# A change to a kernel

A Trainium2 kernel in raw Bass. Each change is traced through the code before it is run; then its result is given, and at the end why.

## The inputs

From the reference program:

~~~python
D_MODEL = 1024
BATCH = 1
SEQ = 256
DEPTH = 2
N_MIXERS = 2
N_HEADS = 16
HEAD_DIM = D_MODEL // N_HEADS
BLOCK_Q = 128
POOL_WINDOWS = (2, 4, 8, 16)
N_POOL_GROUPS = len(POOL_WINDOWS)
POOL_GROUP = D_MODEL // N_POOL_GROUPS
D_FF = 2816
PLE_DIM = 256
EPS = 1e-6
N_MIXERS_2 = 3
HEAD_DIM_2 = 64
N_HEADS_2 = D_MODEL // HEAD_DIM_2
D_FF_2 = 4 * D_MODEL
ROPE_THETA = 10000.0
NORM_EPS = 1e-6
NEG_INF = -1e30
NSA_KV_GROUPS = 4
NSA_CMP_LEN = 32
NSA_CMP_STRIDE = 16
NSA_CMP_HIDDEN = 4 * HEAD_DIM_2
NSA_SEL_LEN = 64
NSA_TOP_N = 16
NSA_WINDOW = 512
NSA_SEL_QBLOCK = 32
NSA_FORCE_BONUS = 1000.0
FOX_QBLOCK = 128
SWA_KV_HEADS = 2
SWA_WINDOW = 128
BAND_QBLOCK = 128
N_LAYERS_A = len(range(0, DEPTH, N_MIXERS_2))
N_LAYERS_B = len(range(1, DEPTH, N_MIXERS_2))
N_LAYERS_C = len(range(2, DEPTH, N_MIXERS_2))
_drawn_inputs = setup_inputs
def setup_inputs(seed=0):
    out = dict(first_inputs(seed))
    for name, value in second_inputs(seed + 1).items():
        if name != "x":
            out[name + "_2"] = value
    return out
def setup_inputs(seed=0):
    import zlib
    import numpy as np
    out = dict(_drawn_inputs(seed))
    spreads = {}
    factors = {'q_norm': 4.208, 'k_norm': 4.619, 'norm_ple': 5.321}
    for name, (base, spread) in spreads.items():
        noise = np.random.default_rng([zlib.crc32(name.encode()), seed]).standard_normal(out[name].shape)
        drawn = base * np.exp(spread * noise) if base else spread * noise
        out[name] = jnp.asarray(drawn.astype(out[name].dtype))
    for name, factor in factors.items():
        out[name] = (out[name] * factor).astype(out[name].dtype)
    return out
~~~

## The kernel

This version passes the check below. Parts that the changes do not touch are left out, as marked.

~~~python
from contextlib import ExitStack
import numpy as np
import concourse.bass as bass
from concourse import mybir
P = 128
TOKENS, DM = 256, 1024
TT = TOKENS // P
KC = DM // P
HEADS, DH = 16, 64
PAIRS = HEADS // 2
SLOT_HEAD = (0, 2, 1, 3)
PAIRED_HALVES = [(0, False), (2, True), (3, True), (1, False), (2, False), (0, True), (3, False), (1, True)]
GROUPS = 4
HG = HEADS // GROUPS
# ... lines 15 to 41 left out
for _name, _n in [("ident", P), ("after_neg", P), ("ones_neg", P), ("ones", P),
                  ("mask", 2 * P), ("cmp_mask", TT * CPAD),
                  ("cmp_valid", TT), ("head_block", HG), ("pick", HEADS)]:
# ... lines 45 to 63 left out
GATES = 5888
# ... lines 65 to 69 left out
NSA_ROUND = [("slc", 0), ("win", 0), ("cmp", None), ("slc", 1), ("win", 1)]
NSA_JOBS = 4 * len(NSA_ROUND)
def nsa_job(n):
    i, thread = divmod(n, 2)
    br, pair = NSA_ROUND[i % len(NSA_ROUND)]
    return thread, 2 * (i // len(NSA_ROUND)) + thread, br, pair
POST = ("nsa", "fox", "mlp")
class Signal:
    def __init__(self, nc, ctx, name, free=0):
        self.sem = ctx.enter_context(nc.semaphore(name))
        self.free = free
        self.seen = {}
    def due(self, who, step=1, turn=None):
        v = self.seen.get(who, 0 if who == "pe" else self.free) + step
        self.seen[who] = v
        if turn is not None:
            v = v + turn.i * turn.each[self]
        return self.sem, v
# ... lines 88 to 90 left out
def network_kernel(nc, stream, x_in, consts_in, cols_in, p_in, count_in, table_in, out):
    f32, f32r = mybir.dt.float32, mybir.dt.float32r
    ALU, ACT, AX = mybir.AluOpType, mybir.ActivationFunctionType, mybir.AxisListType
# ... lines 94 to 102 left out
    with ctx:
# ... lines 104 to 107 left out
        X = sb("X", KC * TOKENS)
# ... lines 109 to 118 left out
        ps = ctx.enter_context(nc.psum_tensor("ps", [P, 8 * 512], f32))
        def bank(b, a=0, n=512):
            return ps[:, b * 512 + a:b * 512 + a + n]
# ... lines 122 to 146 left out
        def two_banks(b):
            return ps[:, b * 512:(b + 2) * 512].rearrange("p (r x) -> p r x", r=2)
# ... lines 149 to 154 left out
        FORGET, PICK = hid_hi[:, 512:512 + TOKENS], hid_hi[:, 768:768 + HEADS]
        HEADS_1 = at(2048, 512)
        def K(name, a=0, n=None):
            o, m = CONST[name]
            return const[:, o + a:o + a + (m - a if n is None else n)]
# ... lines 160 to 162 left out
        def xs(c, n=1):
            return X[:, c * TOKENS:(c + n) * TOKENS]
# ... lines 165 to 185 left out
        ident = K("ident")
# ... lines 187 to 191 left out
        nmax, rsum, coefs = stat[:, 80:96], stat[:, 96:112], stat[:, 112:128]
        cq = stat[:, 128:160]
        def S(name, free=0):
            return Signal(nc, ctx, name, free)
        cols_in_done, const_in, x_in_done = S("cols_in_done"), S("const_in"), [S(f"x_in_done{i}") for i in range(4)]
        piece_in, piece_hi, piece_lo = [S(f"piece_in{k}") for k in range(KC + 4)], S("piece_hi"), S("piece_lo")
        row_in, out_done = S("row_in"), S("out_done")
        raw_in = [S(f"raw_in{r}") for r in range(RAW)]
        hi_done, lo_done, unit_used = S("hi_done"), S("lo_done"), S("unit_used")
        x_ready, normed, squares_ready = S("x_ready"), S("normed"), S("squares_ready")
        copied_act, copied_dve, turned = S("copied_act"), S("copied_dve"), S("turned")
        post_rstd, rows_copied = S("post_rstd"), S("rows_copied")
        squares_added, sums_full = S("squares_added"), S("sums_full")
        var_ready, rstd_ready, rstd_full, rstd_read = S("var_ready"), S("rstd_ready"), S("rstd_full"), S("rstd_read")
        hT_full, hT_hi_done, hT_ready = S("hT_full"), S("hT_hi_done"), S("hT_ready")
        gu_full, scaled, silu_done, second_scaled = S("gu_full"), S("scaled"), S("silu_done"), S("second_scaled")
        rows_ready, rows_turned = S("rows_ready"), S("rows_turned")
        hid_ready, hid_hi_done, hid_split = S("hid_ready"), S("hid_hi_done"), S("hid_split")
        acc_full = S("acc_full")
        proj_full, proj_free = S("proj_full"), [S("proj_free0", 3), S("proj_free1", 3)]
        p_hi_done, p_ready, sg_ready = S("p_hi_done"), S("p_ready"), S("sg_ready")
        u_hi_done, pool_full, pooled = S("u_hi_done"), S("pool_full"), S("pooled")
        sq_ready, ssq_ready, rstdq_ready, qn_ready = S("sq_ready"), S("ssq_ready"), S("rstdq_ready"), S("qn_ready")
        qk_full, tr_act, tr_dve = S("qk_full"), S("tr_act"), S("tr_dve")
# ... lines 216 to 221 stand in the diff
        cos_done, rot_full, rope_done, dup_full, dup_act, taken, nsa_v = (
            S("cos_done"), S("rot_full"), S("rope_done"), S("dup_full"), S("dup_act"), S("taken"), S("nsa_v"))
        gate_exp, gates_turned, hid_exp, masks_ready = S("gate_exp"), S("gates_turned"), S("hid_exp"), S("masks_ready")
        gatesT_ready, hidT_full, hidcV_ready, hid_cmp = S("gatesT_ready"), S("hidT_full"), S("hidcV_ready"), S("hid_cmp")
        gates_ready, win_tmp, win_hi, win_ready = S("gates_ready"), S("win_tmp"), S("win_hi"), S("win_ready")
        hidc_ready, cmp_full, cmp_kv = S("hidc_ready"), S("cmp_full"), S("cmp_kv")
        c_taken, forget_hi, forget_split = S("c_taken"), S("forget_hi"), S("forget_split")
        fl_soft, c_full, c_ready = S("fl_soft"), S("c_full"), S("c_ready")
        qk_taken, v_taken = S("qk_taken"), S("v_taken")
        aside_done = S("aside_done")
        act_step, dve_step, pool_step, odd_done = S("act_step"), S("dve_step"), S("pool_step"), S("odd_done")
        split = {"act": 0, "dve": 0}
        blocks_done = {"pe": 0, "act": 0, "dve": 0}
        def all_of(who, sigs, n):
            for s in sigs:
                s.due(who, n)
        block = ctx.enter_context(nc.Block())
        @block.sync
        def _(sp):
            view = stream.rearrange("(n r) p c -> n r p c", r=RAW)
            def first(r):
                sp.dma_start(raw[:, r * UNIT:(r + 1) * UNIT], view[0, r]).then_inc(raw_in[r].sem, 16)
# ... lines 244 to 266 left out
        def _(pe):
# ... lines 268 to 362 left out
            def spread(b):
                pe.wait_ge(*rstd_ready.due(me))
                for tok in range(TT):
                    mm = nc.tensor.matmul(bank(b, TOKENS + tok * P, P), rstd[:, tok:tok + 1].broadcast_to((P, P)), ident, start=True, stop=True, skip_group_check=True)
                mm.then_inc(rstd_full.sem, 1)
            def sums(s):
# ... lines 369 to 374 left out
                for tok in range(TT):
                    mm = nc.tensor.matmul(bank(7, tok * P, P), at(SQUARES + tok * P, P), K("ones"), start=tok == 0, stop=True, skip_group_check=True)
# ... lines 377 to 491 left out
            def stick(s, u0):
# ... lines 493 to 499 left out
                def scores(g):
# ... lines 501 to 504 left out
                    for s, later in PAIRED_HALVES:
                        h = HG * g + SLOT_HEAD[s]
# ... lines 507 to 515 left out
                def after(g):
# ... lines 517 to 520 left out
                    for b in range(2):
                        nc.tensor.matmul(bank(b), K("after_neg"), nA[:, b * 512:(b + 1) * 512], start=True, stop=False, skip_group_check=True)
                        for s in (2 * b, 2 * b + 1):
                            nc.tensor.matmul(A(0, s, P, P), K("ones_neg"), nB[:, s * P:(s + 1) * P], start=False, stop=True, skip_group_check=True)
                    nc.tensor.matmul(bank(2), K("after_neg"), nB, start=True, stop=True).then_inc(after_full.sem, 1)
# ... lines 526 to 529 left out
                def weighted(g):
# ... lines 531 to 534 left out
                    for pair in range(HG // 2):
                        for tile in range(TT):
                            for j in (2 * pair, 2 * pair + 1):
                                h, s = HG * g + j, SLOT_HEAD[j]
# ... lines 539 to 599 left out
            def fox(s, u0):
# ... lines 601 to 633 left out
                def forget_columns():
                    pe.wait_ge(*c_ready.due(me))
                    for tok in range(TT):
                        mm = nc.tensor.transpose(bank(3, tok * HEADS, HEADS), MINUS_C[0:HEADS, tok * P:(tok + 1) * P], ident[0:HEADS, 0:HEADS])
                    mm.then_inc(c_full.sem, 1)
                def scores(g):
# ... lines 640 to 642 left out
                    for s in range(HG):
                        h = HG * g + SLOT_HEAD[s]
                        pick = PICK[:, h:h + 1].broadcast_to((P, P))
                        nc.tensor.matmul(A(0, s, 0, 256), pick, FORGET, start=s % 2 == 0, stop=False, skip_group_check=True)
                        nc.tensor.matmul(bank(2, s * P, P), pick, FORGET[:, 0:P], start=s == 0, stop=False, skip_group_check=True)
                    for s, first in PAIRED_HALVES:
                        h = HG * g + SLOT_HEAD[s]
# ... lines 650 to 658 left out
                def transposed(g):
                    pe.wait_ge(*pB_ready.due(me))
                    pe.wait_ge(*pA_ready.due(me))
                    for s in range(HG):
# ... lines 663 to 667 left out
                def weighted(g):
# ... lines 669 to 676 left out
                    for pair in range(HG // 2):
                        for tile in range(TT):
                            for j in (2 * pair, 2 * pair + 1):
                                h, s = HG * g + j, SLOT_HEAD[j]
# ... lines 681 to 720 left out
            def group_of(h):
                return h // (2 * HG) * 2 + h % 2
# ... lines 723 to 725 left out
            def nsa(s, u0):
                heads_before = hT_ready.seen[me] + KC
                def q_of(h, a):
                    return arena[rows_of(h), QT + (h // (2 * HG) * HG + h % HG // 2 * 2 + h // HG % 2) * TOKENS + a:][:, 0:P]
                def k_of(br, h, n):
                    return arena[rows_of(h), KT + (0 if br == "slc" else 512) + h // (2 * HG) * TOKENS:][:, 0:n]
                def v_of(br, h, tok):
                    return at(NSA_KV + (0 if br == "slc" else 512) + tok * 256 + group_of(h) * DH, DH)
# ... lines 734 to 789 left out
                def scores(n):
                    thread, g, br, pair = nsa_job(n)
                    a = 2 * thread
                    pe.wait_ge(rope_done.sem, {0: 3, 1: 4, 2: 5, 3: 5, 4: 5, 5: 6, 6: 6}.get(n // 2, 7))
                    if br == "cmp":
                        pe.wait_ge(cmp_kv.sem, 1)
                        for qt in range(TT):
                            for j in range(HG):
                                mm = nc.tensor.matmul(bank(a + j % 2, (qt * 2 + j // 2) * CPAD, CPAD), q_of(HG * g + j, qt * P), cmp_keys(HG * g + j), start=True, stop=True, skip_group_check=True)
# ... lines 799 to 802 left out
                    h = HG * g + 2 * pair
                    for r in range(2):
                        nc.tensor.matmul(bank(a + r, 0, 256), q_of(h + r, P), k_of(br, h + r, 256), start=True, stop=False, skip_group_check=True)
                    for r in range(2):
                        nc.tensor.matmul(bank(a + r, 256, P), q_of(h + r, 0), k_of(br, h + r, P), start=False, stop=False, skip_group_check=True)
                    mask = MASK_M.unsqueeze(1).broadcast_to((P, 2, P))
# ... lines 809 to 811 left out
                def transposed(n):
                    thread, g, br, pair = nsa_job(n)
                    a = 2 * thread
                    eA, eB = exps(n)
                    pe.wait_ge(*pA_ready.due(me))
                    if br == "cmp":
                        for qt in range(TT):
                            mm = nc.tensor.transpose(bank(a, 256 + qt * P, P), eA[:, qt * P:(qt + 1) * P], ident)
                    else:
                        pe.wait_ge(*pB_ready.due(me))
                        for r in range(2):
                            nc.tensor.transpose(bank(a, r * 256, P), eB[:, r * P:(r + 1) * P], ident)
# ... lines 824 to 826 left out
                def weighted(n, then=None):
                    thread, g, br, pair = nsa_job(n)
                    step = 2 * (n // 10) + pair
# ... lines 830 to 833 left out
                    pe.wait_ge(nsa_v.sem, 1 if br == "slc" else 2)
                    if step:
                        pe.wait_ge(hT_ready.sem, heads_before + step)
# ... lines 837 to 840 left out
                    for r in range(2):
                        h = HG * g + 2 * pair + r
                        rows = slice(DH * r, DH * r + DH)
                        nc.tensor.matmul(ps[rows, o:o + TOKENS], v_of(br, h, 0), tA[:, r * 256:(r + 1) * 256], start=br == "slc" and thread == 0, stop=False, skip_group_check=True)
                        nc.tensor.matmul(ps[rows, o + P:o + TOKENS], v_of(br, h, 1), tB[:, r * P:(r + 1) * P], start=False, stop=False, skip_group_check=True)
# ... lines 846 to 911 left out
                pe.wait_ge(gates_ready.sem, 1)
# ... lines 913 to 1002 left out
        def _(act):
# ... lines 1004 to 1015 left out
            def step(ins):
                ins.then_inc(act_step.sem, 1)
                act.wait_ge(*act_step.due(me))
# ... lines 1019 to 1042 left out
            def norm_rows(end, ahead, kind):
                split_to(end + ahead)
                for b in (0, 2, 1, 3):
# ... lines 1046 to 1049 left out
                    nc.scalar.activation(at(SQUARES + b * 512, 512), out_of(kind, b), ACT.Square, accum_out=row_squares[:, b:b + 1]).then_inc(squares_ready.sem, 1)
# ... lines 1051 to 1118 left out
            def stick(s, u0):
# ... lines 1120 to 1131 left out
                def logs(n):
# ... lines 1133 to 1137 left out
                    step(nc.scalar.activation(b, LOGW[n][1], ACT.Abs))
                    nc.scalar.activation(a, a, ACT.Exp, scale=-1.0)
                    step(nc.scalar.activation(b, b, ACT.Exp, scale=-1.0))
                    nc.scalar.activation(a, a, ACT.Ln, bias=1.0)
                    nc.scalar.activation(b, b, ACT.Ln, bias=1.0).then_inc(l_ready.sem, 1)
                def weights(n):
                    act.wait_ge(*warg_ready.due(me))
                    nc.scalar.activation(LOGW[n][0], LOGW[n][0], ACT.Exp)
                    nc.scalar.activation(LOGW[n][1], LOGW[n][1], ACT.Exp).then_inc(w_raw.sem, 1)
# ... lines 1147 to 1190 left out
            def fox(s, u0):
# ... lines 1192 to 1194 left out
                step(nc.scalar.activation(LOG1P, LOGF, ACT.Abs))
                step(nc.scalar.activation(LOG1P, LOG1P, ACT.Exp, scale=-1.0))
                nc.scalar.activation(LOG1P, LOG1P, ACT.Ln, bias=1.0).then_inc(l_ready.sem, 1)
                nc.scalar.activation(PICK, K("pick"), ACT.Copy)
# ... lines 1199 to 1205 left out
                def exponentials():
                    act.wait_ge(*max_ready.due(me))
                    for s in range(HG):
                        for qt in range(TT):
                            e = at(s * 256, 256) if qt else at(1024 + s * P, P)
                            c, to = qt * HG + s, qt * HG + SLOT_HEAD[s]
                            ins = nc.scalar.activation(e, e, ACT.Exp, bias=nmax[:, c:c + 1], accum_out=rsum[:, to:to + 1])
                    ins.then_inc(p_done.sem, 1)
# ... lines 1214 to 1247 left out
                exponentials()
                split_to(u0 + 19)
                copy_transposed()
                heads_high(3)
            def nsa(s, u0):
                def copy_duplicates(kv):
                    for b in range(2):
                        act.wait_ge(*dup_full.due(me))
                        src = bank(4 + b).rearrange("p (g t) -> p g t", g=2)
                        dst = at(NSA_DUP + kv * 1024 + b * 512, 512).rearrange("p (g t) -> p g t", g=2)
                        nc.scalar.activation(dst[0:DH], src[0:DH], ACT.Copy)
                        nc.scalar.activation(dst[DH:P, :, 0:TOKENS - 1], src[DH:P, :, 1:TOKENS], ACT.Copy).then_inc(dup_act.sem, 1)
                def windows_high(kv):
                    if kv:
                        act.wait_ge(unit_used.sem, u0 + 9)
                    else:
                        act.wait_ge(*win_tmp.due(me))
                    nc.scalar.activation(hid_hi[:, 0:NWIN * 16], at(NSA_WIN + kv * 16 * NWIN, NWIN * 16), ACT.Copy).then_inc(win_hi.sem, 1)
                def values(branch, used, b):
                    act.wait_ge(unit_used.sem, used)
                    for tok in range(TT):
                        ins = nc.scalar.activation(at(NSA_KV + branch * 512 + tok * 256, 256), bank(b, tok * 256, 256), ACT.Copy, scale=rstd[:, tok:tok + 1])
# ... lines 1270 to 1283 stand in the diff
                    ins.then_inc(p_done.sem, 1)
                def copy_turned(n):
                    thread, g, br, pair = nsa_job(n)
                    act.wait_ge(*t_full.due(me))
                    if br == "cmp":
                        nc.scalar.activation(cmp_turned(thread), bank(2 * thread, 256, 256), ACT.Copy).then_inc(tA_done.sem, 1)
                    else:
                        nc.scalar.activation(turned_of(n)[0], bank(2 * thread), ACT.Copy).then_inc(tA_done.sem, 1)
                def heads_high(q):
                    act.wait_ge(*hT_full.due(me))
                    if q == 0:
                        act.wait_ge(unit_used.sem, u0 + 15)
                    nc.scalar.activation(pair_of_chunks(hT_hi, q), bank(7).rearrange("p (a t) -> p a t", a=2), ACT.Copy).then_inc(hT_hi_done.sem, 1)
                def hidden_exp(kv):
                    act.wait_ge(unit_used.sem, u0 + 9 + 3 * kv)
                    nc.scalar.activation(HIDC[0:NWIN, kv * CMP_HID:(kv + 1) * CMP_HID], bank(5, 0, CMP_HID)[0:NWIN], ACT.Exp, scale=-1.0).then_inc(hid_exp.sem, 1)
                def hidden_keys():
                    act.wait_ge(*zeros_ready.due(me, 2))
                    act.wait_ge(*hidT_full.due(me))
                    for fc in range(2):
                        ins = nc.scalar.activation(HIDK[:, fc * P:(fc + 1) * P].rearrange("p (g c) -> p g c", g=GROUPS)[:, :, 0:NCMP],
                                                   bank(5, fc * 64, NWIN).rearrange("p (g c) -> p g c", g=GROUPS), ACT.Copy)
                    ins.then_inc(hid_cmp.sem, 1)
                nc.scalar.activation(IDENT_M, ident, ACT.Copy)
                nc.scalar.activation(MASK_M, K("mask", P, P), ACT.Copy).then_inc(masks_ready.sem, 1)
                nc.scalar.preload_act_table(ACT.Exp)
# ... lines 1310 to 1312 left out
                nc.scalar.activation(GATES_T[0:48], GATES_T[0:48], ACT.Exp, scale=-1.0).then_inc(gate_exp.sem, 1)
# ... lines 1314 to 1424 left out
        def _(dve):
# ... lines 1426 to 1435 left out
            def step(ins):
                ins.then_inc(dve_step.sem, 1)
                dve.wait_ge(*dve_step.due(me))
            def piece_low(k):
# ... lines 1440 to 1444 left out
                ins = nc.vector.tensor_tensor(unit_cols(w_lo, r, a * 512, 512), raw[:, r * UNIT + a * 512:r * UNIT + (a + 1) * 512],
# ... lines 1446 to 1451 left out
            def low(s, first, n=2):
                for c in range(first, first + n):
                    dve.wait_ge(*hT_hi_done.due(me))
                    nc.vector.scalar_tensor_tensor(chunk(hT_lo, c), xs(c), C("gains", s * KC + c, 1), f(chunk(hT_hi, c)), ALU.mult, ALU.subtract).then_inc(hT_ready.sem, 1)
            def add_squares(given):
                total = at(SQUARES, 512)
                for b in range(1, 4):
                    dve.wait_ge(squares_ready.sem, given + b + 1)
                    step(nc.vector.tensor_tensor(total, total, at(SQUARES + b * 512, 512), ALU.add))
                nc.vector.tensor_tensor(at(SQUARES, TOKENS), at(SQUARES, TOKENS), at(SQUARES + TOKENS, TOKENS), ALU.add).then_inc(squares_added.sem, 1)
            def mean_square(b):
                dve.wait_ge(*sums_full.due(me))
                nc.vector.tensor_scalar(var, ps[:, b * 512:b * 512 + TT * P:P], 1.0 / DM, EPS, ALU.mult, ALU.add).then_inc(var_ready.sem, 1)
# ... lines 1465 to 1468 left out
            def by_token(n):
                return R.unsqueeze(1).broadcast_to((P, n, TOKENS))
            def chunked(ap):
                return ap.rearrange("p (c t) -> p c t", t=TOKENS)
            def times_rstd(dst, src, scale=None):
                if scale is None:
                    return nc.vector.tensor_tensor(chunked(dst), chunked(src), by_token(2), ALU.mult)
                return nc.vector.scalar_tensor_tensor(chunked(dst), chunked(src), scale, by_token(2), ALU.mult, ALU.mult)
            def ffn(s, u0):
                def one(j, u, t=None):
# ... lines 1479 to 1483 left out
                    for tok in range(TT):
                        dve.wait_ge(*silu_done.due(me, turn=t))
                        ins = nc.vector.scalar_tensor_tensor(at(ACT_AT + tok * 256, 256), bank(b0 + tok, 256, 256), rstd[:, tok:tok + 1],
                                                             sil[:, tok * 256:(tok + 1) * 256], ALU.mult, ALU.mult)
# ... lines 1488 to 1513 left out
            def mlp(s, u0):
                second = at(ACT_AT + 512, 512)
                def one(j, ahead, t=None):
# ... lines 1517 to 1521 left out
                    nc.vector.tensor_tensor(at(ACT_AT, 512), second, second, ALU.mult).then_inc(hid_ready.sem, 1)
# ... lines 1523 to 1545 left out
            def add_to_x(s, kind, end, post):
                more = s + 1 < len(stages)
                if kind in POST:
                    split_to(end + (2 if kind == "nsa" else 3))
                    given = 4 * (s + 1 + post)
                    for tok in range(TT):
                        dve.wait_ge(squares_ready.sem, given + 2 * tok + 1)
                        nc.vector.tensor_copy(rows_of_out(tok), out_bank(tok))
                        step(nc.vector.tensor_scalar(half_var[:, tok:tok + 1], row_squares[:, tok:tok + 1], 1.0 / DM, EPS, ALU.mult, ALU.add))
                        dve.wait_ge(squares_ready.sem, given + 2 * tok + 2)
                        nc.vector.scalar_tensor_tensor(var[:, tok:tok + 1], row_squares[:, tok + 2:tok + 3], 1.0 / DM, half_var[:, tok:tok + 1],
                                                       ALU.mult, ALU.add).then_inc(var_ready.sem, 1)
# ... lines 1558 to 1562 left out
                    nc.vector.tensor_scalar(ROOTS[1], ident, rstd[:, 1:2], None, ALU.mult).then_inc(copied_dve.sem, 1)
                    def add(c):
                        if c % 2 == 0:
                            dve.wait_ge(*turned.due(me))
                        nc.vector.scalar_tensor_tensor(xs(c), turned_bank(c), C("post_gains", post * KC + c, 1), xs(c),
                                                       ALU.mult, ALU.add).then_inc(x_ready.sem, 1)
# ... lines 1569 to 1576 left out
                for b in range(4):
# ... lines 1578 to 1582 left out
                    if kind == "ple":
                        dve.wait_ge(*sg_ready.due(me))
                        step(nc.vector.tensor_tensor(at(b * 512, 512), at(b * 512, 512), acc, ALU.mult))
                        ins = nc.vector.tensor_tensor(xb, xb, at(b * 512, 512), ALU.add)
                    elif kind == "ffn":
                        ins = nc.vector.scalar_tensor_tensor(xb, acc, 0.5, xb, ALU.mult, ALU.add)
                    elif kind == "stick":
                        ins = nc.vector.tensor_tensor(xb, acc, xb, ALU.add)
                    else:
                        for c in (2 * b, 2 * b + 1):
                            ins = nc.vector.scalar_tensor_tensor(xs(c), bank(4 + b, (c % 2) * TOKENS, TOKENS), C("pool_scale", c, 1), xs(c), ALU.mult, ALU.add)
# ... lines 1594 to 1598 left out
            def evacuate(dst, done, parts=1, own=None):
# ... lines 1600 to 1604 left out
                nc.vector.tensor_scalar(dst, src, rstd[:, 1:2], None, ALU.mult).then_inc(proj_free[1].sem, 1)
# ... lines 1606 to 1615 left out
            def stick(s, u0):
                def keys(i, b):
                    for half in range(2):
                        dve.wait_ge(*qk_full.due(me))
                        nc.vector.tensor_scalar(at(i * DM + KT + half * 512, 512), bank(b + half), C("k_gain"), None, ALU.mult).then_inc(tr_dve.sem, 1)
                def head_sums():
                    dve.wait_ge(*sq_ready.due(me))
                    nc.vector.tensor_reduce(ssq, at(ACT_AT, DM).rearrange("p (a d) -> p a d", d=DH), AX.X, ALU.add).then_inc(ssq_ready.sem, 1)
                def normed_heads(off):
                    rows = at(off, DM).rearrange("p (a d) -> p a d", d=DH)
                    dve.wait_ge(*rstdq_ready.due(me))
                    nc.vector.tensor_tensor(rows, rows, rstdq.unsqueeze(2).broadcast_to((P, HEADS, DH)), ALU.mult).then_inc(qn_ready.sem, 1)
                def stay(n):
                    dve.wait_ge(*l_ready.due(me))
                    for nst, z, l in zip(NST[n % 2], LOGW[n], LOGS):
                        ins = nc.vector.scalar_tensor_tensor(nst, z, 0.0, l, ALU.max, ALU.add)
                    ins.then_inc(nst_raw.sem, 1)
                def log_sigmoid(n):
                    dve.wait_ge(*nst_raw.due(me))
                    for z, l in zip(LOGW[n], LOGS):
                        ins = nc.vector.scalar_tensor_tensor(z, z, 0.0, l, ALU.min, ALU.subtract)
# ... lines 1637 to 1687 left out
            def slots(ap):
                return ap.rearrange("p (pair odd) -> p odd pair", odd=2).unsqueeze(3)
            def fox(s, u0):
# ... lines 1691 to 1694 left out
                def masked_scores(g):
                    dve.wait_ge(*s_full.due(me))
                    for s in range(HG):
                        h = HG * g + SLOT_HEAD[s]
                        nc.vector.scalar_tensor_tensor(at(s * 256, 256), A(0, s, 0, 256), cq[:, HEADS + h:HEADS + h + 1], K("mask"), ALU.add, ALU.add)
                        ins = nc.vector.scalar_tensor_tensor(at(1024 + s * P, P), bank(2, s * P, P), cq[:, h:h + 1], K("mask", P, P), ALU.add, ALU.add)
                    step(ins)
                    nc.vector.tensor_reduce(nmax[:, 0:HG], at(1024, 512).rearrange("p (h k) -> p h k", h=HG), AX.X, ALU.max, negate=True)
                    nc.vector.tensor_reduce(nmax[:, HG:2 * HG], at(0, 1024).rearrange("p (h k) -> p h k", h=HG), AX.X, ALU.max, negate=True).then_inc(max_ready.sem, 1)
                def weights():
                    dve.wait_ge(*p_done.due(me))
                    nc.vector.reciprocal(coefs[:, 0:TT * HG], rsum[:, 0:TT * HG]).then_inc(coef_ready.sem, 1)
                    dve.wait_ge(*coef_ready.due(me))
                    A = at(0, 1024).rearrange("p (o a k) -> p o a k", o=2, a=2)
                    nc.vector.tensor_tensor(A, A, slots(coefs[:, HG:2 * HG]).broadcast_to((P, 2, 2, 2 * P)), ALU.mult).then_inc(pA_ready.sem, 1)
# ... lines 1710 to 1719 left out
                step(nc.vector.tensor_tensor(LOGF, bank(0, 0, TOKENS), R, ALU.mult))
# ... lines 1721 to 1723 left out
                step(nc.vector.scalar_tensor_tensor(LOGF, LOGF, 0.0, LOG1P, ALU.min, ALU.subtract))
                nc.vector.tensor_tensor_scan(MINUS_C, K("ones")[:, 0:1].broadcast_to((P, TOKENS)), LOGF, 0.0, ALU.mult, ALU.subtract).then_inc(c_ready.sem, 1)
# ... lines 1726 to 1731 left out
                nc.vector.tensor_scalar(cq, bank(3, 0, 2 * HEADS), -1.0, None, ALU.mult).then_inc(c_taken.sem, 1)
# ... lines 1733 to 1763 left out
            def nsa(s, u0):
                gates = at(GATES, 96).rearrange("p (t h x) -> p t h x", t=TT, x=3)
                cmp_rows = TT * HG
# ... lines 1767 to 1769 left out
                def rope(n, b, dst):
# ... lines 1771 to 1774 left out
                    step(nc.vector.tensor_tensor(x, bank(b).rearrange("p (c t) -> p c t", c=2),
                                                 table("sin").unsqueeze(1).broadcast_to((P, 2, TOKENS)), ALU.mult))
                    nc.vector.tensor_tensor(dst, dst, q, ALU.add).then_inc(rope_done.sem, 1)
                def windows(kv):
                    dve.wait_ge(*dup_act.due(me, 2))
                    hf = CMP_LEN // 2
                    pos = C("cmp_pos", kv * hf, hf).unsqueeze(2).unsqueeze(3).broadcast_to((P, hf, GROUPS, NCMP))
                    src = at(NSA_DUP + kv * 1024, 1024).rearrange("p (g b j) -> p j g b", g=GROUPS, j=CMP_STRIDE)[:, 0:CMP_STRIDE:2]
                    dst = at(NSA_WIN + kv * 16 * NWIN, 16 * NWIN).rearrange("p (j g b) -> p j g b", j=hf, g=GROUPS)
                    q = hf // 2
                    nc.vector.tensor_tensor(dst[:, 0:q], src[:, :, :, 0:NCMP], pos[:, 0:q], ALU.add)
                    nc.vector.tensor_tensor(dst[:, q:hf], src[:, :, :, 1:NCMP + 1], pos[:, q:hf], ALU.add).then_inc(win_tmp.sem, 1)
                def low_windows(kv):
                    dve.wait_ge(*win_hi.due(me))
                    nc.vector.tensor_tensor(hid_lo[:, 0:NWIN * 16], at(NSA_WIN + kv * NWIN * 16, NWIN * 16), f(hid_hi[:, 0:NWIN * 16]), ALU.subtract).then_inc(win_ready.sem, 1)
                def maxima(n):
                    thread, g, br, pair = nsa_job(n)
                    a, c = 2 * thread, 4 * thread
                    dve.wait_ge(*s_full.due(me))
                    if br == "cmp":
                        S = exps(n)[0][:, 0:256]
                        m3 = K("cmp_mask").rearrange("p (t c) -> p t c", t=TT)
                        for qt in range(TT):
                            ins = nc.vector.tensor_tensor(S[:, qt * P:(qt + 1) * P].rearrange("p (r j c) -> p r j c", r=2, j=2),
                                                          two_banks(a)[:, :, qt * 2 * CPAD:(qt + 1) * 2 * CPAD].rearrange("p r (j c) -> p r j c", j=2),
                                                          m3[:, qt:qt + 1, :].unsqueeze(1).broadcast_to((P, 2, 2, CPAD)), ALU.add)
                            if qt == TT - 1:
                                step(ins)
                        m, rows = nmax[:, 8:16], S.rearrange("p (a d) -> p a d", a=cmp_rows)
# ... lines 1804 to 1835 stand in the diff
                    dve.wait_ge(*t_full.due(me))
                    nc.vector.tensor_copy(turned_of(n)[1], bank(2 * nsa_job(n)[0] + 1, 0, 256)).then_inc(tB_done.sem, 1)
                def heads_low(q):
                    dve.wait_ge(*hT_hi_done.due(me))
                    nc.vector.tensor_tensor(pair_of_chunks(hT_lo, q), bank(7).rearrange("p (a t) -> p a t", a=2), f(pair_of_chunks(hT_hi, q)), ALU.subtract).then_inc(hT_ready.sem, 1)
                def gates_down():
                    dve.wait_ge(*gate_exp.due(me))
                    step(nc.vector.tensor_scalar(GATES_T[0:48], GATES_T[0:48], 1.0, None, ALU.add))
                    nc.vector.reciprocal(GATES_T[0:48], GATES_T[0:48]).then_inc(gatesT_ready.sem, 1)
                def hidden(kv):
                    dve.wait_ge(*hid_exp.due(me))
                    e = HIDC[0:NWIN, kv * CMP_HID:(kv + 1) * CMP_HID]
                    step(nc.vector.tensor_scalar(e, e, 1.0, None, ALU.add))
                    step(nc.vector.reciprocal(e, e))
                    nc.vector.tensor_tensor(e, e, bank(5, 0, CMP_HID)[0:NWIN], ALU.mult).then_inc(hidc_ready.sem, 1)
                def hidden_values():
                    dve.wait_ge(*hid_cmp.due(me))
                    dve.wait_ge(*zeros_ready.due(me, 2))
                    for fc in range(2):
                        dst = HIDV[:, fc * 512:(fc + 1) * 512].rearrange("p (g r c) -> p g r c", g=GROUPS, r=HG)
                        ins = nc.vector.tensor_copy(dst[:, :, :, 0:NCMP], bank(5, 128 + fc * 64, NWIN).rearrange("p (g c) -> p g c", g=GROUPS).unsqueeze(2).broadcast_to((P, GROUPS, HG, NCMP)))
                    ins.then_inc(hidcV_ready.sem, 1)
                def compressed():
# ... lines 1859 to 1861 left out
                    for r in range(2):
                        for j in range(2):
                            ins = nc.vector.tensor_scalar(CMP_V.rearrange("p (s t j r d) -> p s t j r d", s=2, t=2, j=2, r=2)[:, :, :, j, r],
                                                          by_group[:, :, r].unsqueeze(2).broadcast_to((P, 2, 2, DH)), K("head_block", 2 * r + j, 1), None, ALU.mult)
                    ins.then_inc(cmp_kv.sem, 1)
                mean_square(7)
                split_to(u0 + 5)
                take_rstd(7)
                take(u0 + 1, 0, QS[0])
                take(u0 + 2, 1, at(NSA_V, 512))
                take(u0 + 3, 2, QS[1])
                split_to(u0 + 6)
                dve.wait_ge(row_in.sem, 64)
                rope(1, 0, at(NSA_K, 512))
                split_to(u0 + 7)
                rope(2, 2, at(KT, 512))
                dve.wait_ge(rope_done.sem, 1)
                take(u0 + 4, 3, QS[0], QSCALE)
                windows(1)
                dve.wait_ge(unit_used.sem, u0 + 5)
                nc.vector.tensor_tensor(GATES_T[0:48], bank(6, 0, TOKENS)[0:48], R[0:48], ALU.mult).then_inc(scaled.sem, 1)
                rope(3, 3, at(QT, 512))
                gates_down()
                split_to(u0 + 8)
# ... lines 1886 to 1891 stand in the diff
                maxima(1)
                weights(0)
                low_windows(0)
                split_to(u0 + 9)
                weights(1)
                rope(4, 7, at(KT + 512, 512))
                split_to(u0 + 10)
                copy_turned(0)
                split_to(u0 + 11)
                maxima(2)
                copy_turned(1)
                low_windows(1)
                weights(2)
                hidden(0)
                split_to(u0 + 12)
                maxima(3)
                copy_turned(2)
                weights(3)
                split_to(u0 + 13)
                copy_turned(3)
                split_to(u0 + 14)
                hidden(1)
                hidden_values()
# ... lines 1915 to 1980 left out
            def pool(s, u0):
# ... lines 1982 to 1984 left out
                for b in range(2):
                    b0 = 2 * (blocks_done[me] % 3)
                    blocks_done[me] += 1
                    for tok in range(TT):
                        dve.wait_ge(*u_hi_done.due(me))
                        nc.vector.scalar_tensor_tensor(pool_u(hid_lo, hT_lo, b, tok, 0, 512), bank(b0 + tok), rstd[:, tok:tok + 1],
                                                       f(pool_u(hid_hi, hT_hi, b, tok, 0, 512)), ALU.mult, ALU.subtract).then_inc(proj_free[tok].sem, 1)
# ... lines 1992 to 1998 left out
                for b in range(4):
# ... lines 2000 to 2003 left out
                    inv = at(7168 + b * TOKENS, TOKENS).unsqueeze(1).broadcast_to((P, 2, TOKENS))
                    nc.vector.tensor_tensor(at(2048 + b * 512, 512).rearrange("p (c t) -> p c t", c=2),
                                            bank(b).rearrange("p (c t) -> p c t", c=2), inv, ALU.mult).then_inc(pooled.sem, 1)
# ... lines 2007 to 2043 left out
        def _(pool):
            me = "pool"
            def step(ins):
                ins.then_inc(pool_step.sem, 1)
                pool.wait_ge(*pool_step.due(me))
            def inverse_rms(sums, tmp, dst, n, width):
                step(nc.gpsimd.tensor_scalar(tmp, sums, 1.0 / width, EPS, ALU.mult, ALU.add))
                return nc.gpsimd.tensor_tensor(dst, tmp, nhalf[:, 0:n], ALU.pow)
            def inverse_rms_of_tokens():
                pool.wait_ge(*var_ready.due(me))
                nc.gpsimd.tensor_tensor(rstd, var, nhalf[:, 0:TT], ALU.pow).then_inc(rstd_ready.sem, 1)
            def add_squares():
                total = at(SQUARES, 512)
                pool.wait_ge(*squares_ready.due(me))
                for b in range(1, 4):
                    pool.wait_ge(*squares_ready.due(me))
                    step(nc.gpsimd.tensor_tensor(total, total, at(SQUARES + b * 512, 512), ALU.add))
                nc.gpsimd.tensor_tensor(at(SQUARES, TOKENS), at(SQUARES, TOKENS), at(SQUARES + TOKENS, TOKENS), ALU.add).then_inc(squares_added.sem, 1)
            def causal_zero(z, heads):
                return nc.gpsimd.affine_select(out=z, in_=z, compare_op=ALU.is_gt, fill=0.0, base=0,
                                               pattern=[[0, heads], [1, P]], channel_multiplier=-1)
            def diagonal_zero(a, b):
                causal_zero(a.rearrange("p (h q) -> p h q", h=HG)[:, :, 0:P], HG)
                return causal_zero(b.rearrange("p (h q) -> p h q", h=HG), HG)
            def nsa():
                pool.dma_start(at(TABLE, NTABLE), table_in).then_inc(row_in.sem, 16)
                pool.wait_ge(row_in.sem, 64)
                def times_cos(n, done, dst):
                    pool.wait_ge(taken.sem, done)
                    nc.gpsimd.tensor_tensor(dst.rearrange("p (c t) -> p c t", c=2), QS[(n - 1) % 2].rearrange("p (c t) -> p c t", c=2),
                                            table("cos").unsqueeze(1).broadcast_to((P, 2, TOKENS)), ALU.mult).then_inc(cos_done.sem, 1)
                def first_tile_weights(n):
# ... lines 2076 to 2082 stand in the diff
                times_cos(2, 3, at(KT, 512))
                times_cos(3, 4, at(QT, 512))
                pool.wait_ge(win_tmp.sem, 1)
                nc.gpsimd.memset(HIDV, 0.0).then_inc(zeros_ready.sem, 1)
                times_cos(4, 5, at(KT + 512, 512))
                for n in range(4):
                    first_tile_weights(n)
                pool.wait_ge(win_ready.sem, 2)
                nc.gpsimd.memset(HIDK, 0.0).then_inc(zeros_ready.sem, 1)
                for i in range(3):
                    times_cos(5 + i, 6 + i, at(QT + 512 + i * 512, 512))
                for n in range(4, NSA_JOBS):
                    first_tile_weights(n)
            def fox_first_tile_weights():
                for _ in range(GROUPS):
                    pool.wait_ge(*coef_ready.due(me))
                    E = at(1024, 512).rearrange("p (o a k) -> p o a k", o=2, a=2)
                    c = coefs[:, 0:HG].rearrange("p (pair odd) -> p odd pair", odd=2)
                    nc.gpsimd.tensor_tensor(E, E, c.unsqueeze(3).broadcast_to((P, 2, 2, P)), ALU.mult).then_inc(pB_ready.sem, 1)
            pool.wait_ge(proj_free[1].sem, 3)
            layer, before = 0, ""
            for (kind, _), nxt in zip(stages, stages[1:] + [("", 0)]):
# ... lines 2105 to 2111 left out
                if kind == "stick":
                    for block in range(4):
                        pool.wait_ge(*ssq_ready.due(me))
                        inverse_rms(ssq, varq, rstdq, HEADS, DH).then_inc(rstdq_ready.sem, 1)
# ... lines 2116 to 2178 left out
def constants():
# ... lines 2180 to 2192 left out
    put("cmp_valid", (t >= CMP_LEN - 1).astype(np.float32).reshape(TT, P).T)
    put("head_block", i[:, None] // CPAD == np.arange(HG)[None, :])
    head = (i < HEADS)[:, None]
    put("pick", (i[:, None] == np.arange(HEADS)[None, :]) | (i[:, None] == 32 + np.arange(HEADS)[None, :]))
# ... lines 2197 to 2209 left out
def small_parameters(v):
# ... lines 2211 to 2223 left out
    put("b_f", np.tile(np.pad(v["fox_b_f_2"][0], (0, 32 - HEADS)), P // 32)[:, None])
    return out
def kernel(**inputs):
# ... lines 2227 to 2241 left out
    q = q.reshape(DM, 2, 2, HG, DH).transpose(0, 1, 3, 2, 4).reshape(DM, DM)
    qs = [q[:, 256 * i:256 * (i + 1)] for i in range(4)]
    head = np.array([4 * (2 * s + r) + 2 * j + t for s in range(2) for t in range(2) for j in range(2) for r in range(2)])
    gates = w[:, 2560:].reshape(DM, HEADS, 3)[:, head].reshape(DM, 3 * HEADS)
    gates = np.concatenate([gates, np.zeros((DM, P - 3 * HEADS), np.float32)], axis=1)
    w1 = v["nsa_cmp_w1_2"][0]
    for part in (kc, vc, ks, qs[0], gates, kw, vs, w1[0], vw, w1[1], qs[1], qs[2], qs[3]):
        units += as_units(chunks(part))
    units += out_units(v["nsa_w_out_2"][0].reshape(HEADS, DH, DM)[head].reshape(DM, DM)) + mlp_units(v["mlp_w_up_2"][0], v["mlp_w_down_2"][0])
    w = v["fox_w_in_2"][0]
    logits = np.concatenate([w[:, 3072:], np.zeros((DM, 32 - HEADS), np.float32)], axis=1)
# ... lines 2253 to 2259 left out
    arrays = {
# ... lines 2261 to 2265 left out
        "counts": np.ascontiguousarray(np.broadcast_to(counts.reshape(1, -1), (P, 4 * TOKENS))),
# ... lines 2267 to 2274 left out
~~~

## The check

Each version is built for the chip and then run in the instruction-level simulator with its race detector on. The run must end, and the outputs must be finite and agree with the reference within bounds. A version can fail by a data race, a semaphore race, a deadlock, NaN or inf, wrong values, a read of memory that it has not written, or a refusal by the build. The simulator fills memory that was never written with NaN and refuses most reads of bytes that still belong to an earlier tile.

## Change 1, to the kernel above

~~~diff
--- before.py
+++ after.py
@@ -216,6 +216,7 @@
         z_full, z_used, l_ready, l_used, nst_raw, nst_ready = S("z_full"), S("z_used"), S("l_ready"), S("l_used"), S("nst_raw"), S("nst_ready")
         after_full, warg_ready, w_raw, w_ready = S("after_full"), S("warg_ready"), S("w_raw"), S("w_ready")
         s_full, s_used, max_ready, p_done = S("s_full"), S("s_used"), S("max_ready"), S("p_done")
+        maxB_ready, eB_done, coefB_ready = S("maxB_ready"), S("eB_done"), S("coefB_ready")
         t_full, tA_done, tB_done = S("t_full"), S("tA_done"), S("tB_done")
         coef_ready, pA_ready, pB_ready = S("coef_ready"), S("pA_ready"), S("pB_ready")
         zeros_ready = S("zeros_ready")
@@ -1270,14 +1271,17 @@
                     ins.then_inc(nsa_v.sem, 1)
                 def exponentials(n):
                     thread, g, br, pair = nsa_job(n)
-                    act.wait_ge(*max_ready.due(me))
                     eA, eB = exps(n)
                     if br == "cmp":
+                        act.wait_ge(*max_ready.due(me))
                         nc.scalar.activation(eA[:, 0:256], eA[:, 0:256], ACT.Exp).then_inc(p_done.sem, 1)
                         return
                     a, c = 2 * thread, 4 * thread
+                    act.wait_ge(*maxB_ready.due(me))
                     for r in range(2):
-                        nc.scalar.activation(eB[:, r * P:(r + 1) * P], bank(a + r, 256, P), ACT.Exp, bias=nmax[:, c + r:c + r + 1], accum_out=rsum[:, c + r:c + r + 1])
+                        ins = nc.scalar.activation(eB[:, r * P:(r + 1) * P], bank(a + r, 256, P), ACT.Exp, bias=nmax[:, c + r:c + r + 1], accum_out=rsum[:, c + r:c + r + 1])
+                    ins.then_inc(eB_done.sem, 1)
+                    act.wait_ge(*max_ready.due(me))
                     for r in range(2):
                         ins = nc.scalar.activation(eA[:, r * 256:(r + 1) * 256], bank(a + r, 0, 256), ACT.Exp, bias=nmax[:, c + 2 + r:c + 3 + r],
                                                    accum_out=rsum[:, c + 2 + r:c + 3 + r])
@@ -1804,32 +1808,33 @@
                         step(nc.vector.tensor_reduce(m, rows, AX.X, ALU.max, negate=True))
                         nc.vector.tensor_tensor(rows, rows, m.unsqueeze(2).broadcast_to((P, cmp_rows, CPAD)), ALU.add).then_inc(max_ready.sem, 1)
                         return
-                    nc.vector.tensor_reduce(nmax[:, c:c + 2], two_banks(a)[:, :, 256:384], AX.X, ALU.max, negate=True)
+                    nc.vector.tensor_reduce(nmax[:, c:c + 2], two_banks(a)[:, :, 256:384], AX.X, ALU.max, negate=True).then_inc(maxB_ready.sem, 1)
                     nc.vector.tensor_reduce(nmax[:, c + 2:c + 4], two_banks(a)[:, :, 0:256], AX.X, ALU.max, negate=True).then_inc(max_ready.sem, 1)
                 def weights(n):
                     thread, g, br, pair = nsa_job(n)
                     c = 4 * thread
-                    dve.wait_ge(*p_done.due(me))
                     if n == 0:
-                        dve.wait_ge(gates_ready.sem, 1)
+                        dve.wait_ge(gates_ready.sem, 2)
                     eA, eB = exps(n)
                     if br == "cmp":
+                        dve.wait_ge(*p_done.due(me))
                         rows = eA[:, 0:256].rearrange("p (a d) -> p a d", a=cmp_rows)
                         total, coef = rsum[:, 8:16], coefs[:, 8:16]
-                        c3 = coef.rearrange("p (t h) -> p t h", t=TT)
                         step(nc.vector.tensor_reduce(total, rows, AX.X, ALU.add))
                         step(nc.vector.reciprocal(coef, total))
                         step(nc.vector.tensor_tensor(coef.rearrange("p (t r j) -> p t r j", t=TT, r=2), coef.rearrange("p (t r j) -> p t r j", t=TT, r=2),
                                                      gates[:, :, HG * g:HG * (g + 1), 0].rearrange("p t (j r) -> p t r j", r=2), ALU.mult))
-                        step(nc.vector.tensor_tensor(c3, c3, K("cmp_valid").unsqueeze(2).broadcast_to((P, TT, HG)), ALU.mult))
                         nc.vector.tensor_tensor(rows, rows, coef.unsqueeze(2).broadcast_to((P, cmp_rows, CPAD)), ALU.mult).then_inc(pA_ready.sem, 1)
                         return
                     coef = coefs[:, c:c + 4]
-                    c3 = coef.rearrange("p (t h) -> p t h", t=TT)
                     h = HG * g + 2 * pair
-                    step(nc.vector.reciprocal(coef, rsum[:, c:c + 4]))
-                    nc.vector.tensor_tensor(c3, c3, gates[:, :, h:h + 2, 1 if br == "slc" else 2], ALU.mult).then_inc(coef_ready.sem, 1)
-                    dve.wait_ge(*coef_ready.due(me))
+                    x = 1 if br == "slc" else 2
+                    dve.wait_ge(*eB_done.due(me))
+                    step(nc.vector.reciprocal(coef[:, 0:2], rsum[:, c:c + 2]))
+                    nc.vector.tensor_tensor(coef[:, 0:2], coef[:, 0:2], gates[:, 0, h:h + 2, x], ALU.mult).then_inc(coefB_ready.sem, 1)
+                    dve.wait_ge(*p_done.due(me))
+                    step(nc.vector.reciprocal(coef[:, 2:4], rsum[:, c + 2:c + 4]))
+                    step(nc.vector.tensor_tensor(coef[:, 2:4], coef[:, 2:4], gates[:, 1, h:h + 2, x], ALU.mult))
                     A = eA.rearrange("p (h k) -> p h k", h=2)
                     nc.vector.tensor_tensor(A, A, coef[:, 2:4].unsqueeze(2).broadcast_to((P, 2, 2 * P)), ALU.mult).then_inc(pA_ready.sem, 1)
                 def copy_turned(n):
@@ -1886,6 +1891,8 @@
                 windows(0)
                 dve.wait_ge(*gates_turned.due(me))
                 nc.vector.tensor_copy(at(GATES, 96), bank(6, 256, 96)).then_inc(gates_ready.sem, 1)
+                dve.wait_ge(gates_ready.sem, 1)
+                nc.vector.tensor_tensor(gates[:, :, :, 0], gates[:, :, :, 0], K("cmp_valid").unsqueeze(2).broadcast_to((P, TT, HEADS)), ALU.mult).then_inc(gates_ready.sem, 1)
                 maxima(0)
                 dve.wait_ge(rope_done.sem, 2)
                 take(u0 + 6, 7, QS[1])
@@ -2076,7 +2083,7 @@
                     thread, g, br, pair = nsa_job(n)
                     if br == "cmp":
                         return
-                    pool.wait_ge(*coef_ready.due(me))
+                    pool.wait_ge(*coefB_ready.due(me))
                     B = exps(n)[1].rearrange("p (h k) -> p h k", h=2)
                     nc.gpsimd.tensor_tensor(B, B, coefs[:, 4 * thread:4 * thread + 2].unsqueeze(2).broadcast_to((P, 2, P)), ALU.mult).then_inc(pB_ready.sem, 1)
                 times_cos(1, 1, at(NSA_K, 512))
~~~

### Trace

1. The diff, hunk by hunk.
- Hunk 1: three new signals, `maxB_ready`, `eB_done`, `coefB_ready`, each with `free=0`.
- Hunk 2, ScalarE `exponentials(n)`: the `max_ready` wait moves into the cmp branch and to just before the `eA` loop. The `eB` loop now waits on `maxB_ready` and increments `eB_done`. It reads `bank(a + r, 256, P)` and `nmax[:, c + r]` and writes `eB` and `rsum[:, c + r]`.
- Hunk 3, VectorE: the first reduce of `maxima` increments `maxB_ready`. In `weights`, the `gates_ready` wait becomes 2, the `p_done` wait moves, the `cmp_valid` step is removed, the coefficients are made in two halves, and `coef_ready` is no longer used in nsa.
- Hunk 4, VectorE: a new in-place multiply of `gates[:, :, :, 0]` by `cmp_valid`, with a second `gates_ready` increment.
- Hunk 5, GpSimd `first_tile_weights`: waits on `coefB_ready` instead of `coef_ready`.

2. Jobs. `NSA_JOBS` = 4 × 5 = 20. `nsa_job(0)`: thread 0, slc, pair 0, so a = 0, c = 0, banks 0 and 1. `nsa_job(1)`: thread 1, a = 2, c = 4, banks 2 and 3. Jobs 4, 5, 14 and 15 have i % 5 = 2 and are cmp. Job 19: i = 9, win, pair 1, thread 1. There are 16 jobs that are not cmp.

3. Semaphore counts. Do increments and waits still pair up?
- `maxB_ready`: 16 increments by VectorE, 16 `due` waits by ScalarE. Job 0 gives 1, job 3 gives 4, job 6 gives 5, job 19 gives 16; both sides skip the cmp jobs.
- `eB_done`: 16 from ScalarE, 16 waits in VectorE `weights`.
- `coefB_ready`: 16 from VectorE, 16 waits on GpSimd, which returns early for cmp.
- `max_ready` and `p_done`: one increment and one wait per job in either branch, 20 each.
- `coef_ready`: nsa loses one increment, one VectorE wait and one GpSimd wait per job. `due` counts per waiter, so fox starts at 1 on all three sides.
Each of these has a single incrementing engine, and the counts match.

4. Deadlock. VectorE runs `maxima(0)`, `maxima(1)`, `weights(0)`. ScalarE `exponentials(0)` needs `maxB_ready` ≥ 1 and `max_ready` ≥ 1, both given in `maxima(0)`. `weights(0)` needs `eB_done` ≥ 1, which comes before the `p_done` it needed already. Each new wait is met no later than the wait it replaces, so no cycle is added.

5. PSUM banks in job 0. VectorE issues two reduces:
- `tensor_reduce(nmax[:, 0:2], two_banks(0)[:, :, 256:384], ...).then_inc(maxB_ready.sem, 1)`
- `tensor_reduce(nmax[:, 2:4], two_banks(0)[:, :, 0:256], ...).then_inc(max_ready.sem, 1)`

`two_banks(0)` is `ps[:, 0:1024]` split with r = 2. The second reduce therefore reads columns 0:256 of bank 0 and columns 0:256 of bank 1, on all 128 partitions.
ScalarE now passes `act.wait_ge(*maxB_ready.due(me))` once the first reduce completes. It then reads `bank(0, 256, P)` = `ps[:, 256:384]` in bank 0 and `bank(1, 256, P)` = `ps[:, 768:896]` in bank 1, also on 128 partitions.

6. Does any line keep those ScalarE reads apart from the second reduce? Before the change, `act.wait_ge(*max_ready.due(me))` stood at the top, so both reduces had completed before ScalarE touched a bank. That wait now stands after the `eB` loop. On the VectorE side nothing lies between the two reduces, so the second does not wait on `eB_done`. The second reduce and the two `eB` activations are both released by the end of the first reduce, and neither waits on the other.
The columns are disjoint (0:256 against 256:384) and both accesses are reads. The Trainium skill, "PSUM — Partial Sum Buffer", states that two different engines on one bank and 32-partition quadrant at once raise `PSUM_COLLISION`. It names a ScalarE read against a VectorE read, disjoint columns included, and says colliding readers mostly get wrong data. Its exceptions are different banks or different quadrants; here the banks are the same and both operands cover all four quadrants. The second reduce streams 2 × 256 = 512 elements per partition, so it has real duration when ScalarE is released. This is an unordered pair on banks 0 and 1 in job 0, on banks 2 and 3 in job 1, and again in every job that is not cmp up to job 19.

7. `rsum` and `coefs` halves. `reciprocal(coef[:, 0:2], rsum[:, c:c + 2])` follows `eB_done`, which is attached to the r = 1 activation. The r = 0 activation carries no increment of its own, so its `accum_out` is covered only through the later instruction on that FIFO queue; the increment is placed on the last of a loop just as for `p_done`. The printed lines show no separate hazard, and this stays a minor doubt. ScalarE meanwhile writes `rsum[:, c + 2:c + 4]`, which are other SBUF bytes. Both reciprocals and the second multiply are inside `step`, which orders the same-engine reads. GpSimd reads `coefs[:, 4 * thread:4 * thread + 2]` after `coefB_ready`, while VectorE writes only `coef[:, 2:4]` and `eA`. GpSimd scales `eB`, written before `eB_done`, which precedes `coefB_ready`.

8. Earlier overwrite of `coef[:, 0:2]`. For job 2 (c = 0) the write follows `eB_done` = 3, `maxB_ready` = 3 and `s_full`. GpSimd's read in job 0 ends with `pB_ready`, awaited by `transposed(0)` on TensorE. `copy_turned(0)` waits on `t_full` and stands before `maxima(2)` and `weights(2)` on VectorE, which orders the read before the write.

9. Gate indices. `c3` was `(t h)` with t = 2, so `coef[:, 0:2]` is tile 0 and `coef[:, 2:4]` tile 1. `gates[:, 0, h:h + 2, x]` and `gates[:, 1, h:h + 2, x]` are the same factors, shape [128, 2], all in SBUF.

10. The moved `cmp_valid` factor. `gates[:, :, :, 0]` is [128, 2, 16], and the broadcast is (P, TT, HEADS) = [128, 2, 16]. `dve.wait_ge(gates_ready.sem, 1)` orders it after the copy, and `weights(0)` waits for 2. The cmp coefficient is still 1/total × gate × valid, and the removed `step` carried only its own `dve_step` increment and wait. TensorE keeps `pe.wait_ge(gates_ready.sem, 1)`; both increments come from VectorE and 1 is first reached by the copy out of bank 6. What TensorE does after that wait is left out.

11. Weighing. Counts, values and operands hold in steps 3, 4 and 7 to 10, and no space is added beyond three semaphores. The fault is in steps 5 and 6: the ScalarE reads of `bank(a + r, 256, P)` have lost their ordering against the VectorE reduce of `two_banks(a)[:, :, 0:256]`. The missing order is in the code on every schedule and is first met in job 0. The remaining doubt is whether the detector reports read against read on disjoint columns. The forecast is a PSUM bank conflict, reported as a data race.

Verdict before the run: it fails with a data race (chance of passing: 10 in 100).

### Result

The version failed with a data race.

~~~text
PsumBankConflict: PSUM bank conflict (core 0): Activation READ(ps) and the earlier DVE READ(ps) both use PSUM bank 0, partitions 0-31, and nothing orders them: the earlier instruction is DVE instruction #532 and engine Activation is only synchronized with DVE instructions through #531.
Prior Instruction I-10375 : DVE TensorReduce out=[dt.float32@stat_set+82:[[160, 128], [1, 2]]] in=[dt.float32@ps_set:[[4096, 128], [512, 2], [1, 256]]] op=AluOpType.max axis=AxisListType.X negate=True  update:S[max_ready]++1
Current Instruction I-8671 : ACT Activation wait:S[maxB_ready]>=1 out=[dt.float32@arena_set+512:[[11264, 128], [1, 128]], dt.float32@stat_set+96:[[160, 128], [1, 1]]] in=[dt.float32@ps_set+256:[[4096, 128], [1, 128]], dt.float32@stat_set+80:[[160, 128], [1, 1]], 1, 0] func=ActivationFunctionType.Exp 
~~~

## Trying a fix

Steps 5 and 6 found this fault. DVE #532 is the `max_ready` reduce over columns 0:256 of both banks; the ACT `Exp` waits only for `maxB_ready` >= 1, thus DVE through #531, and reads bank 0 at 256. Waiting for `max_ready` before the `eB` loop restores the order.

~~~diff
--- before.py
+++ after.py
@@ -217,5 +217,5 @@
         after_full, warg_ready, w_raw, w_ready = S("after_full"), S("warg_ready"), S("w_raw"), S("w_ready")
         s_full, s_used, max_ready, p_done = S("s_full"), S("s_used"), S("max_ready"), S("p_done")
-        maxB_ready, eB_done, coefB_ready = S("maxB_ready"), S("eB_done"), S("coefB_ready")
+        eB_done, coefB_ready = S("eB_done"), S("coefB_ready")
         t_full, tA_done, tB_done = S("t_full"), S("tA_done"), S("tB_done")
         coef_ready, pA_ready, pB_ready = S("coef_ready"), S("pA_ready"), S("pB_ready")
@@ -1278,9 +1278,8 @@
                         return
                     a, c = 2 * thread, 4 * thread
-                    act.wait_ge(*maxB_ready.due(me))
+                    act.wait_ge(*max_ready.due(me))
                     for r in range(2):
                         ins = nc.scalar.activation(eB[:, r * P:(r + 1) * P], bank(a + r, 256, P), ACT.Exp, bias=nmax[:, c + r:c + r + 1], accum_out=rsum[:, c + r:c + r + 1])
                     ins.then_inc(eB_done.sem, 1)
-                    act.wait_ge(*max_ready.due(me))
                     for r in range(2):
                         ins = nc.scalar.activation(eA[:, r * 256:(r + 1) * 256], bank(a + r, 0, 256), ACT.Exp, bias=nmax[:, c + 2 + r:c + 3 + r],
@@ -1809,5 +1808,5 @@
                         nc.vector.tensor_tensor(rows, rows, m.unsqueeze(2).broadcast_to((P, cmp_rows, CPAD)), ALU.add).then_inc(max_ready.sem, 1)
                         return
-                    nc.vector.tensor_reduce(nmax[:, c:c + 2], two_banks(a)[:, :, 256:384], AX.X, ALU.max, negate=True).then_inc(maxB_ready.sem, 1)
+                    nc.vector.tensor_reduce(nmax[:, c:c + 2], two_banks(a)[:, :, 256:384], AX.X, ALU.max, negate=True)
                     nc.vector.tensor_reduce(nmax[:, c + 2:c + 4], two_banks(a)[:, :, 0:256], AX.X, ALU.max, negate=True).then_inc(max_ready.sem, 1)
                 def weights(n):
~~~

Both reduces finish before ScalarE reads either bank, in every job that is not cmp. `max_ready` keeps one wait per job, 20 in all, and no deadlock is added. `eB_done` and `coefB_ready` still let GpSimd scale `eB` before the `eA` exponentials end; `transposed` awaits `pA_ready` as well, so TensorE stays off the banks. The remaining risk is a left-out user of `gates_ready` or of the halves of `coefs`, hidden by this early failure. A pass is likely. Chance of passing: 89 in 100.

The patched version passed the check.

The pass confirms that one wait for `max_ready` ahead of the `eB` loop orders both reduces before ScalarE's reads; the patched version was not run on a chip. This cures the fault. It gives up the start of the `eB` exponentials during the second reduce. The `coefB_ready` split and the moved `cmp_valid` factor stay, and no run tested either alone.

## Why change 1 failed

The deciding rule comes from the Trainium skill, "PSUM — Partial Sum Buffer": two engines may not use one bank and quadrant at once, even for two reads of disjoint columns. By that page a chip is harmed too: `PSUM_COLLISION`, status 1004, and mostly wrong data for colliding readers (not run on a chip). In the original kernel `act.wait_ge(*max_ready.due(me))` at the top of `exponentials` protected these reads.

The trace in hindsight. The forecast before the first run was right, and steps 5 and 6 decided it. Step 4 holds one false sentence, "Each new wait is met no later than the wait it replaces": `dve.wait_ge(gates_ready.sem, 2)` replaces a wait for 1 and is met later. Its conclusion stands, since VectorE issues both `gates_ready` increments itself before `weights(0)`. Step 3's "per job" for `coef_ready` holds only for the 16 jobs that are not cmp, which changes nothing in its count for fox.

The result settles step 11's doubt: the detector reports read against read on disjoint columns. Step 7's doubt about the r = 0 `accum_out` remains in the patched version, which keeps `eB_done` on the last activation; the simulator accepts it, which settles nothing about the chip. Steps 4 and 8 rested partly on left-out lines (the ScalarE and TensorE call order), and step 10 left TensorE's work after `gates_ready` unseen.

To carry over. When a semaphore is split so that one engine starts using PSUM earlier, list every PSUM access of the other engines that is then no longer ordered against it, first those that the signalling engine issues after the new increment. Compare by bank and quadrant, not by column; two reads collide too.
